# A change to a kernel

A Trainium2 kernel in Tile. Each change is traced through the code before it is run; then its result is given, and at the end why.

## The inputs

From the reference program:

~~~python
D_MODEL = 1024
BATCH = 1
SEQ = 1024
DEPTH = 1
SSM_EXPAND = 2
SSM_D_INNER = SSM_EXPAND * D_MODEL
SSM_HEADDIM = 64
SSM_HEADS = SSM_D_INNER // SSM_HEADDIM
SSM_GROUPS = 4
SSM_HEADS_PER_GROUP = SSM_HEADS // SSM_GROUPS
SSM_STATE = 128
SSM_CONV = 4
SSM_CHUNK = 128
SSM_CONV_DIM = SSM_D_INNER + 2 * SSM_GROUPS * SSM_STATE
SSM_DT_MIN = 0.001
SSM_DT_MAX = 0.1
ATTN_HEADS = 16
ATTN_KV_HEADS = 2
ATTN_HEADDIM = 64
ATTN_GROUP = ATTN_HEADS // ATTN_KV_HEADS
WINDOW = 128
REL_BUCKETS = 32
REL_MAX_DIST = 128
D_FF = 2816
FFN_CONV = 3
DEEPNORM_ALPHA = (2.0 * DEPTH) ** 0.25
DEEPNORM_BETA = (8.0 * DEPTH) ** -0.25
LN_EPS = 1e-5
RMS_EPS = 1e-5
Z_COLS = SSM_D_INNER
XBC_COLS = SSM_CONV_DIM
DT_COLS = SSM_HEADS
Q_COLS = ATTN_HEADS * ATTN_HEADDIM
KV_COLS = ATTN_KV_HEADS * ATTN_HEADDIM
GATE_COLS = 2 * D_MODEL
IN_COLS = Z_COLS + XBC_COLS + DT_COLS + Q_COLS + 2 * KV_COLS + GATE_COLS
kernel_name = 'hybrid_ssd_swa_sink_convffn_deepnorm'
~~~

The reference program's inputs, by name, type and shape:

~~~text
x: float32 [1, 1024, 1024]
rel_bias: float32 [32, 16]
w_in: float32 [1, 1024, 8480]
b_gate: float32 [1, 2048]
ssm_conv_w: float32 [1, 4, 3072]
ssm_conv_b: float32 [1, 3072]
ssm_dt_bias: float32 [1, 32]
ssm_a_log: float32 [1, 32]
ssm_d: float32 [1, 32]
ssm_norm_w: float32 [1, 2048]
attn_sinks: float32 [1, 16]
w_branch_ssm: float32 [1, 2048, 1024]
w_branch_attn: float32 [1, 1024, 1024]
w_mix_out: float32 [1, 1024, 1024]
ln1_g: float32 [1, 1024]
ln1_b: float32 [1, 1024]
w_up: float32 [1, 1024, 5632]
ffn_conv_w: float32 [1, 3, 5632]
ffn_conv_b: float32 [1, 5632]
w_down: float32 [1, 2816, 1024]
ln2_g: float32 [1, 1024]
ln2_b: float32 [1, 1024]
~~~

## The kernel

This version passes the check below. Parts that the changes do not touch are left out, as marked.

~~~python
import numpy as np
from contextlib import ExitStack
import concourse.bass as bass
import concourse.tile as tile
from concourse import mybir
from concourse._compat import with_exitstack
F32 = mybir.dt.float32
F32R = mybir.dt.float32r
I32 = mybir.dt.int32
AF = mybir.ActivationFunctionType
ALU = mybir.AluOpType
AX = mybir.AxisListType
P = 128
T = 1024
D = 1024
KT = 8
NZ, NXS, NG = 16, 16, 4
NH = 32
NF = 22
TZ, TXS, TB, TC, TQ, TK, TV, TG = 0, 16, 32, 36, 40, 48, 49, 50
LY = 2
EA = 'G'
EL = 'GGGG'
SB = 4
C2 = 3
L0 = 1
LT = 'h'
LF = 1
TT = 'hbbb'
FR = 3
DGS = (1,3)
AN = 3
SL = 4
NP = 1
NE = 2
RR = 5
MG = 6
DL = 7
G3 = 6
GPAT = [1, 0] * 4 + [0] * 8
HOLD = 1
ALPHA = float(2.0 ** 0.25)
NEG = -1.0e30
CHUNKS = (range(0, 6), range(6, 14), range(14, 22))
C_XBC = 0
C_FFN = C_XBC + 24 * 5
C_GB = C_FFN + 44 * 4
C_NW = C_GB + 16
C_D = C_NW + 16
NCOL = C_D + 16
K_ID = 0
K_LE = 128
K_GT = 256
K_UP = 384
K_LAST = 512
NCST = 640
@with_exitstack
def hybrid(ctx: ExitStack, tc: tile.TileContext, xT, xn, win, wdt, wbr, wmix, wup, wdn,
           cols, cst, onehot, relb, dtb, sinks, lnp, out, dbg=None):
    nc = tc.nc
    V, A, PE, G = nc.vector, nc.scalar, nc.tensor, nc.gpsimd
    dbg = dbg or {}
    def f(ap):
        return ap.bitcast(F32)
    cpool = ctx.enter_context(tc.tile_pool(reuse_waits="tile", name="cpool", bufs=1))
    dram = ctx.enter_context(tc.tile_pool(reuse_waits="tile", name="dram", bufs=1, space=bass.MemoryType.DRAM))
    wp = ctx.enter_context(tc.tile_pool(reuse_waits="tile", name="wp", bufs=2))
    rpad = ctx.enter_context(tc.tile_pool(reuse_waits="tile", name="rpad", bufs=1, side="right"))
    rpad.tile([P, 120], F32, name="rpadt")
    colt = cpool.tile([P, NCOL], F32, name="colt")
    onet = cpool.tile([P, 2], F32, name="onet")
    idt = cpool.tile([P, P], F32, name="idt")
    ident = idt
    ysc = [dram.tile([P, T], F32, name=f"ysc{i}") for i in range(24)]
    rsc = [dram.tile([8, P], F32, name=f"rsc{i}") for i in range(4)]
    acd = dram.tile([NH, T], F32, name="acd")
    gsc = [dram.tile([P, T], F32, name=f"gsc{i}") for i in range(16)]
    def col(i):
        return colt[:, i:i + 1]
    def split(raw, hi, lo, eng=None):
        A.copy(hi, raw)
        (eng or V).tensor_tensor(lo, raw, f(hi), ALU.subtract)
    def load_w(src, nm, eng=None):
        raw = wp.tile([P, 1024], F32, tag="wraw", name=f"wraw_{nm}")
        nc.sync.dma_start(raw, src)
        hi = wp.tile([P, 1024], F32R, tag="whi", name=f"whi_{nm}")
        lo = wp.tile([P, 1024], F32R, tag="wlo", name=f"wlo_{nm}")
        split(raw, hi, lo, eng)
        return hi, lo
    def rsqrt(v, y, a):
        V.tensor_scalar(y.bitcast(I32), v.bitcast(I32), 1, None, ALU.logical_shift_right)
        V.tensor_scalar(y.bitcast(I32), y.bitcast(I32), -1, 0x5F3759DF, ALU.mult, ALU.add)
        for _ in range(3):
            V.tensor_tensor(a, y, y, ALU.mult)
            V.tensor_tensor(a, a, v, ALU.mult)
            V.tensor_scalar(a, a, -0.5, 1.5, ALU.mult, ALU.add)
            V.tensor_tensor(y, y, a, ALU.mult)
    def silu_half(h, t):
        A.activation(t, h, AF.Tanh)
        V.scalar_tensor_tensor(h, t, 1.0, h, ALU.add, ALU.mult)
    def conv(p, h, c0, taps):
        A.activation(h, p, AF.Identity, bias=col(c0 + taps), scale=col(c0 + taps - 1))
        for s in range(1, taps):
            V.scalar_tensor_tensor(h[:, s:], p[:, :T - s], col(c0 + taps - 1 - s), h[:, s:],
                                   ALU.mult, ALU.add)
    with ExitStack() as ph1:
        xp = ph1.enter_context(tc.tile_pool(reuse_waits="tile", name="xp", bufs=1))
        cp1 = ph1.enter_context(tc.tile_pool(reuse_waits="tile", name="cp1", bufs=1))
        cstt = cp1.tile([P, NCST], F32, name="cstt")
        xr_ = ExitStack()
        xraw = xr_.enter_context(tc.tile_pool(reuse_waits="tile", name="xraw", bufs=4, side="right"))
        pd = ph1.enter_context(tc.tile_pool(reuse_waits="tile", name="pd", bufs=2, space=bass.MemoryType.PSUM))
        pmx = {}
        def ps(nm):
            return pmx["p"].tile([P, 512], F32, tag="ps", name=nm)
        mle = cstt[:, K_LE:K_LE + P]
        mgt = cstt[:, K_GT:K_GT + P]
        wdr = xraw.tile([P, 256], F32, bufs=1, name="wdr")
# ... lines 119 to 121 left out
        pdt = pd.tile([P, T], F32, tag="pd", name="pdt")
        for k in range(KT):
            raw = xraw.tile([P, 1024], F32, tag="xraw", name=f"xraw{k}")
            (nc.scalar if k % 2 else nc.sync).dma_start(raw, xT[k * P:(k + 1) * P, :])
            h = xp.tile([P, T], F32R, name=f"xh{k}")
            l = xp.tile([P, T], F32R, name=f"xl{k}")
# ... lines 128 to 144 left out
        def dense(i):
            hi, lo = pre.pop(i) if i in pre else load_w(win[i], f"in{i}", G)
            p = pd.tile([P, T], F32, tag="pd", name=f"pd{i}")
            for k in range(KT):
                n = 0
                for w, x in ((hi, xh[k]), (hi, xl[k]), (lo, xh[k])):
                    for q in range(2):
                        PE.matmul(p[:, q * 512:(q + 1) * 512], w[:, k * P:(k + 1) * P],
                                  x[:, q * 512:(q + 1) * 512], start=k == 0 and n == 0,
                                  stop=k == KT - 1 and n == 2)
                    n += 1
            return p
        with ExitStack() as ssm:
            pmx["p"] = ssm.enter_context(tc.tile_pool(reuse_waits="tile", name="pm", bufs=4,
                                                      space=bass.MemoryType.PSUM))
            cp = ssm.enter_context(tc.tile_pool(reuse_waits="tile", name="ssmc", bufs=1))
            dx = ExitStack()
            dtp = dx.enter_context(tc.tile_pool(reuse_waits="tile", name="dtp", bufs=1))
            dtn = cp.tile([P, 256], F32, name="dtn")
            acn = cp.tile([P, 256], F32, name="acn")
            ddec = cp.tile([P, 256], F32, name="ddec")
            cdec = cp.tile([P, 256], F32, name="cdec")
            dts = cp.tile([P, 4], F32, name="dts")
# ... lines 168 to 170 left out
            def tq(nm, dt=F32):
                return dtp.tile([P, 256], dt, name=nm)
# ... lines 173 to 211 left out
            xsp = ssm.enter_context(tc.tile_pool(reuse_waits="tile", name="xsp", bufs=8))
            bcp = ssm.enter_context(tc.tile_pool(reuse_waits="tile", name="bcp", bufs=2))
            sp = ssm.enter_context(tc.tile_pool(reuse_waits="tile", name="sp", bufs=2))
            stp = ssm.enter_context(tc.tile_pool(reuse_waits="tile", name="stp", bufs=5))
            def v3(t):
                return t.rearrange("p (h q) -> p h q", q=64)
            def c3(t):
                return t.rearrange("p (c l) -> p c l", l=P)
            def bch(t, g, c):
                o = c * NH + g * 8
                return t[:, o:o + 8].unsqueeze(2).to_broadcast([P, 8, 64])
            tb, tcc, txs = {}, {}, {}
            def xbc(i, pool, tag, nm):
                h = pool.tile([P, T], F32, tag=tag, name=nm)
                conv(dense(i + TXS), h, C_XBC + 5 * i, 4)
                t = sp.tile([P, T], F32, tag="tmp", name="t_" + nm)
                silu_half(h, t)
                return h
            def load_b(g):
                tb[g] = xbc(16 + g, bcp, "bT", f"bT{g}")
            def load_c(g):
                tcc[g] = xbc(20 + g, bcp, "cT", f"cT{g}")
            def load_xs(g, i):
                txs[g, i] = xbc(4 * g + i, xsp, "xs", f"xs{g}_{i}")
            S = {}
            def prep(g, hf):
                bT, cT = tb[g], tcc[g]
                if hf == 0:
                    st = stp.tile([P, 512], F32, tag="st", name=f"st{g}_0")
# ... lines 241 to 244 left out
                pc = ps("pc")
# ... lines 246 to 248 left out
                cbm = sp.tile([P, 512], F32, tag="cbm", name="cbm")
                V.tensor_tensor(c3(cbm), c3(pc), mle.unsqueeze(1).to_broadcast([P, 4, P]), ALU.mult)
                pb = ps("pb")
                for j, c in enumerate(ch):
                    PE.transpose(pb[:, j * P:(j + 1) * P], bT[:, c * P:(c + 1) * P], ident)
                bn = sp.tile([P, 512], F32, tag="bn", bufs=1, name="bn")
                A.copy(bn, pb)
                xdts, sts = [], []
                for j, c in enumerate(ch):
# ... lines 258 to 260 left out
                    xdt = sp.tile([P, 512], F32, tag="xdt", bufs=5, name="xdt")
# ... lines 262 to 264 left out
                    if c < 7:
                        xdd = sp.tile([P, 512], F32, tag="xdd", name="xdd")
# ... lines 267 to 269 left out
                        ns = stp.tile([P, 512], F32, tag="st", name=f"st{g}_{c + 1}")
# ... lines 271 to 275 left out
            def unit(g, hf, i):
                cbm, xdts, sts, ch = S["cbm"], S["xdts"], S["sts"], S["ch"]
                h0 = 8 * g + 2 * i
                m = sp.tile([P, 2, 512], F32, tag="m", bufs=3, name="m")
                nc.sync.dma_start(m, bass.AP(acd.tensor, acd.offset + h0 * T + hf * 512,
                                             [[0, P], [T, 2], [1, 512]]))
                ee = sp.tile([P, 512], F32, tag="ee", name="ee")
# ... lines 283 to 286 left out
                V.tensor_tensor(m4, m4, ah.unsqueeze(3).to_broadcast([P, 2, 4, P]), ALU.subtract)
                V.tensor_scalar(m, m, 0.0, None, ALU.min)
                A.activation(m, m, AF.Exp)
                V.tensor_tensor(m, m, cbm.unsqueeze(1).to_broadcast([P, 2, 512]), ALU.mult)
                yo = ps("yo")
                for j, c in enumerate(ch):
                    PE.matmul(yo[:, j * P:(j + 1) * P], sts[j][:, i * P:(i + 1) * P],
                              tcc[g][:, c * P:(c + 1) * P], start=True, stop=True)
                xsl = txs[g, i][:, hf * 512:(hf + 1) * 512]
                V.tensor_tensor(ee, yo, ee, ALU.mult)
                V.scalar_tensor_tensor(ee, xsl, col(C_D + 4 * g + i), ee, ALU.mult, ALU.add)
                yd = ps("yd")
                for j in range(4):
                    for hh in range(2):
                        PE.matmul(yd[hh * 64:hh * 64 + 64, j * P:(j + 1) * P],
                                  xdts[j][:, i * P + hh * 64:i * P + hh * 64 + 64],
                                  m[:, hh, j * P:(j + 1) * P], start=True, stop=True)
                V.tensor_tensor(xsl, yd, ee, ALU.add)
            def zgate(g, i):
                x = txs[g, i]
                pz = dense(TZ + 4 * g + i)
                t = sp.tile([P, T], F32, tag="tmp", name="tz")
# ... lines 309 to 311 left out
                if i == 0:
                    S["ss"] = sp.tile([P, T], F32, tag="ss", bufs=1, name="ss")
                    A.activation(S["ss"], x, AF.Square)
                else:
                    A.activation(t, x, AF.Square)
                    V.tensor_tensor(S["ss"], S["ss"], t, ALU.add)
                nc.sync.dma_start(ysc[4 * g + i], x)
            def sums(g):
                pr = ps("pr")
                for t in range(8):
                    PE.matmul(pr[:, 2 * t:2 * t + 2], S["ss"][:, t * P:(t + 1) * P], onet,
                              start=True, stop=True)
                rt = sp.tile([P, 24], F32, tag="rt", name="rt")
                v, y, a_ = rt[:, 0:8], rt[:, 8:16], rt[:, 16:24]
# ... lines 326 to 330 left out
                rw = sp.tile([8, P], F32, tag="rw", name="rw")
                A.copy(rw, pt[:8, :P])
                nc.sync.dma_start(rsc[g], rw)
            def gate(i, pool, tag):
                pg = dense(TG + i)
                t = pool.tile([P, T], F32, tag=tag, name="gt")
                A.activation(t, pg, AF.Tanh, bias=col(C_GB + i), scale=0.5)
                nc.sync.dma_start(gsc[i], t)
# ... lines 339 to 342 left out
            for g in range(NG):
                nx = g + 1 < NG
                fill = [lambda: load_b(g + 1), lambda: load_c(g + 1)] + \
                       [lambda i=i: load_xs(g + 1, i) for i in range(4)] if nx else \
                       [lambda i=i: gate(i, sp, "tmp") for i in range(G3)]
                fill = fill[::-1]
                def go():
                    if fill:
                        fill.pop()()
# ... lines 352 to 362 left out
        onp = ctx.enter_context(tc.tile_pool(reuse_waits="tile", name="onp", bufs=1, side="right"))
        yrp_ = ctx.enter_context(ExitStack())
        yrp = yrp_.enter_context(tc.tile_pool(reuse_waits="tile", name="yrp", bufs=3, side="right"))
        with ExitStack() as att:
            cp = att.enter_context(tc.tile_pool(reuse_waits="tile", name="attc", bufs=1))
            gtp = att.enter_context(tc.tile_pool(reuse_waits="tile", name="gtp", bufs=1, side="right"))
            ap_ = att.enter_context(tc.tile_pool(reuse_waits="tile", name="attw", bufs=2))
            prt = cstt[:, K_UP:K_UP + P].bitcast(I32)
            snk = cp.tile([P, 16], F32, name="snk")
            nc.scalar.dma_start(snk, sinks.partition_broadcast(P))
            negt = cp.tile([P, P], F32, name="negt")
            V.memset(negt, NEG)
            oh = cp.tile([32, P + 16], F32, name="oh")
            nc.scalar.dma_start(oh[:, :P], onehot)
            nc.scalar.dma_start(oh[:, P:], relb)
            pa = att.enter_context(ExitStack())
            pmx["p"] = pa.enter_context(tc.tile_pool(reuse_waits="tile", name="pm1", bufs=4,
                                                     space=bass.MemoryType.PSUM))
            pt = ps("ptt")
            PE.matmul(pt[:16, :P], oh[:, P:], oh[:, :P], start=True, stop=True)
            trow = cp.tile([16, P], F32, name="trow")
            A.copy(trow, pt[:16, :P])
            bsc = dram.tile([16, P, P], F32, name="bsc")
            nc.scalar.dma_start(bsc, trow.unsqueeze(1).to_broadcast([16, P, P]))
            bias = cp.tile([P, 16, P], F32, name="bias")
# ... lines 388 to 390 left out
            k1 = [cp.tile([P, T], F32R, name=f"k1_{v}") for v in range(2)]
            k2 = [cp.tile([P, T], F32R, name=f"k2_{v}") for v in range(2)]
            for v in range(2):
                s_, o_ = slice(64 * v, 64 * v + 64), slice(64 - 64 * v, 128 - 64 * v)
                A.copy(k1[v][s_], pk[s_])
                A.copy(k1[v][o_], pk[s_])
                V.tensor_tensor(k2[v][s_], pk[s_], f(k1[v][s_]), ALU.subtract)
                A.copy(k2[v][o_], f(k2[v][s_]))
            pv = dense(TV)
            vT = ap_.tile([P, T], F32, tag="vT", bufs=1, name="vT")
            A.copy(vT, pv)
            vn = cp.tile([P, T], F32, name="vn")
            for q in range(2):
                pt = ps("pvt")
                for j in range(4):
                    n = 4 * q + j
                    PE.transpose(pt[:, j * P:(j + 1) * P], vT[:, n * P:(n + 1) * P], ident)
                A.copy(vn[:, q * 512:(q + 1) * 512], pt)
            pa.close()
            pma = att.enter_context(tc.tile_pool(reuse_waits="tile", name="pma", bufs=1,
                                                 space=bass.MemoryType.PSUM))
            lastpy = [None]
            gates = list(range(15, G3 - 1, -1))
            for hp in range(8):
                kv = hp // 4
                pq = dense(TQ + hp)
                qs = [ap_.tile([P, T], F32R, tag="qs", bufs=4, name="qs") for _ in range(2)]
                for v in range(2):
                    s_, o_ = slice(64 * v, 64 * v + 64), slice(64 - 64 * v, 128 - 64 * v)
                    A.activation(qs[v][s_], pq[s_], AF.Copy, scale=0.125)
                    V.scalar_tensor_tensor(qs[v][o_], pq[s_], 0.125, f(qs[v][s_]),
                                           ALU.mult, ALU.subtract)
                yat = ap_.tile([P, T], F32, tag="yat", name="yat")
                pprev = [None, None]
                for hf in range(2):
                    pts = []
                    for v in range(2):
                        h = 2 * hp + v
                        s3 = ap_.tile([P, 4, P], F32, tag="s3", bufs=6, name="s3")
                        for b in range(2):
                            psc = pma.tile([P, 512], F32, tag="psc", bufs=2, name="psc")
                            for j in range(2):
                                n = 4 * hf + 2 * b + j
                                n0 = max(n - 1, 0)
                                for w, kk in enumerate((k1[kv], k2[kv])):
                                    PE.matmul(psc[:, j * 256:(j + 1) * 256], qs[v][:, n * P:(n + 1) * P],
                                              kk[:, n0 * P:n0 * P + 256], start=w == 0, stop=w == 1)
                            p4 = psc.rearrange("p (n w k) -> p n w k", n=2, w=2)
                            if hf == 0 and b == 0:
                                A.copy(s3[:, 0, :], p4[:, 0, 0, :])
                                A.copy(s3[:, 1, :], p4[:, 1, 1, :])
                                V.copy_predicated(s3[:, 0, :], prt, negt)
                                V.copy_predicated(s3[:, 1, :], prt, p4[:, 1, 0, :])
                            else:
                                A.copy(s3[:, 2 * b:2 * b + 2, :], p4[:, :, 1, :])
                                V.copy_predicated(s3[:, 2 * b:2 * b + 2, :],
                                                  prt.unsqueeze(1).to_broadcast([P, 2, P]), p4[:, :, 0, :])
                        V.tensor_tensor(s3, s3, bias[:, h:h + 1, :].to_broadcast([P, 4, P]), ALU.add)
                        mx = ap_.tile([P, 16], F32, tag="mx", bufs=4, name="mx")
                        V.tensor_reduce(mx[:, 0:4], s3, AX.X, ALU.max)
                        V.tensor_scalar(mx[:, 0:4], mx[:, 0:4], snk[:, h:h + 1], None, ALU.max)
                        G.tensor_tensor(s3, s3, mx[:, 0:4].unsqueeze(2).to_broadcast([P, 4, P]), ALU.subtract)
                        A.activation(s3, s3, AF.Exp)
# ... lines 454 to 458 left out
                        ptp = pma.tile([P, 512], F32, tag="ptp", bufs=1, name="ptp")
                        for j in range(4):
                            PE.transpose(ptp[:, j * P:(j + 1) * P], s3[:, j, :], ident)
                        pcur = ap_.tile([P, 512], F32, tag="pcur", bufs=3, name="pcur")
                        pprv = ap_.tile([P, 512], F32, tag="pprv", bufs=3, name="pprv")
# ... lines 464 to 468 left out
                    py = pma.tile([P, 512], F32, tag="py", bufs=1, name="py")
                    for j in range(4):
                        n = 4 * hf + j
                        for v in range(2):
                            o = py[64 * v:64 * v + 64, j * P:(j + 1) * P]
                            vc = n * P + 64 * kv
                            lastpy[0] = PE.matmul(o, vn[:, vc:vc + 64], pts[v][0][:, j * P:(j + 1) * P],
                                      start=True, stop=n == 0)
                            if n:
                                PE.matmul(o, vn[:, vc - P:vc - P + 64], pts[v][1][:, j * P:(j + 1) * P],
                                          start=False, stop=True)
                    A.copy(yat[:, hf * 512:(hf + 1) * 512], py)
                    for _ in range(GPAT[2 * hp + hf]):
                        gate(gates.pop(), gtp, "gt")
                nc.sync.dma_start(ysc[16 + hp], yat)
            while len(gates) > HOLD:
                gate(gates.pop(), gtp, "gt")
            with tc.issue_after(lastpy[0].ins):
                while gates:
                    gate(gates.pop(), gtp, "gt")
# ... lines 489 to 493 left out
    if "stop1" in dbg:
        return
    hps = ctx.enter_context(ExitStack())
    sps = ctx.enter_context(ExitStack())
    tts = ctx.enter_context(ExitStack())
    hp_ = hps.enter_context(tc.tile_pool(reuse_waits="tile", name="hp", bufs=1))
    def layernorm(r, tp, lnt, parts=1, spare=False):
        st = tp.tile([P, 12], F32, tag="lnst", name="lnst")
        V.bn_stats(st[:, 0:6], r[:, 0:512])
        V.bn_stats(st[:, 6:12], r[:, 512:1024])
        mv = tp.tile([P, 8], F32, tag="lnmv", name="lnmv")
        V.bn_aggr(mv[:, 0:2], st)
        v, y, a = mv[:, 2:3], mv[:, 3:4], mv[:, 4:5]
        n = D // parts
        sl = [slice(i * n, (i + 1) * n) for i in range(parts)]
        nm = mv[:, 5:6]
        V.tensor_scalar(nm, mv[:, 0:1], -1.0, None, ALU.mult)
        for q in range(2):
            s_ = slice(q * 512, (q + 1) * 512)
            A.activation(r[:, s_], r[:, s_], AF.Identity, bias=nm)
            G.tensor_tensor(r[:, s_], r[:, s_], lnt[0][:, s_], ALU.mult)
        V.tensor_scalar(v, mv[:, 1:2], 1e-5, None, ALU.add)
        V.tensor_scalar(y.bitcast(I32), v.bitcast(I32), 1, None, ALU.logical_shift_right)
        V.tensor_scalar(y.bitcast(I32), y.bitcast(I32), -1, 0x5F3759DF, ALU.mult, ALU.add)
        for _ in range(3):
            V.scalar_tensor_tensor(a, y, y, v, ALU.mult, ALU.mult)
            V.tensor_scalar(a, a, -0.5, 1.5, ALU.mult, ALU.add)
            V.tensor_tensor(y, y, a, ALU.mult)
        for s_ in sl:
            if spare:
                A.activation(r[:, s_], r[:, s_], AF.Copy, scale=y)
                G.tensor_tensor(r[:, s_], r[:, s_], lnt[1][:, s_], ALU.add)
            else:
                V.scalar_tensor_tensor(r[:, s_], r[:, s_], y, lnt[1][:, s_], ALU.mult, ALU.add)
            yield s_
    hh_ = [hp_.tile([P, KT, 512], F32R, name=f"hh{q}") for q in range(2)]
    hl_ = [hp_.tile([P, KT, 512], F32R, name=f"hl{q}") for q in range(2)]
    hsc = [dram.tile([P, D], F32, name=f"hsc{t}") for t in range(8)]
    asc = [dram.tile([len(c), P, T], F32, name=f"asc{n}") for n, c in enumerate(CHUNKS)]
    bp_ = ctx.enter_context(ExitStack())
    bp = bp_.enter_context(tc.tile_pool(reuse_waits="tile", name="bp", bufs=8, side="right"))
    wm = []
    def load_mix():
        k = len(wm)
        raw = yp.tile([P, T], F32, tag="rr", bufs=1, name="mraw") if k < RR else \
            wp.tile([P, 1024], F32, tag="wraw", name="mraw")
        nc.sync.dma_start(raw, wmix[k * P:(k + 1) * P, :])
        tag = "ba" if k % 2 else "bs"
        hi = bp.tile([P, D], F32R, tag=tag, name=f"mh{k}")
        lo = bp.tile([P, D], F32R, tag=tag, name=f"ml{k}")
        split(raw, hi, lo, G if k < MG else V)
        wm.append((hi, lo))
    with ExitStack() as ph2:
        pds = [ph2.enter_context(tc.tile_pool(reuse_waits="tile", name=f"pdd{v}", bufs=2, space=bass.MemoryType.PSUM))
               for v in range(2)]
        yp = ph2.enter_context(tc.tile_pool(reuse_waits="tile", name="yp", bufs=4))
        res = {}
        yset = {}
        def load_y(c):
            ys = yset[c] = []
            if c < 4:
                rr = onp.tile([P, T], F32, tag="on", name="rr") if c == 0 else \
                    yp.tile([P, T], F32, tag="rr", bufs=1, name="rr")
                nc.sync.dma_start(rr, bass.AP(rsc[c].tensor, rsc[c].offset, [[0, P], [1, T]]))
            for k in range(4):
                raw = yrp.tile([P, 1024], F32, tag="yraw", name="yraw")
# ... lines 560 to 562 left out
                h = yp.tile([P, T], F32R, tag="yh", name="yh")
                l = yp.tile([P, T], F32R, tag="yl", name="yl")
                split(raw, h, l)
                ys.append((h, l))
        load_y(0)
        for c in range(6):
            which = "a" if c >= 4 else "s"
            ys = yset[c]
            for d2 in range(4):
                if d2 == LY and c < 5:
                    load_y(c + 1)
                hi, lo = load_w(wbr[c, d2], "br")
                for dd in range(2):
                    d = 2 * d2 + dd
                    p = pds[1 - dd].tile([P, T], F32, tag="pd", name="pbr")
                    for k in range(4):
                        o = dd * 512 + k * P
                        n = 0
                        for w, x in ((hi, ys[k][0]), (hi, ys[k][1]), (lo, ys[k][0])):
                            for q in range(2):
                                PE.matmul(p[:, q * 512:(q + 1) * 512], w[:, o:o + P],
                                          x[:, q * 512:(q + 1) * 512], start=k == 0 and n == 0,
                                          stop=k == 3 and n == 2)
                            n += 1
                    if c in (0, 4):
                        r = bp.tile([P, T], F32, tag="b" + which, name=f"b{which}{d}")
                        res[which, d] = r
                        A.copy(r, p)
                    elif c < 5:
                        r = res[which, d]
                        V.tensor_tensor(r, r, p, ALU.add)
                    if c == 3:
                        gt = yrp.tile([P, 1024], F32, tag="yraw", name="graw")
                        nc.sync.dma_start(gt, gsc[d])
                        V.scalar_tensor_tensor(r, gt, 1.0, r, ALU.add, ALU.mult)
                    if c == 5:
                        r = res["a", d]
                        gt = yrp.tile([P, 1024], F32, tag="yraw", name="graw")
                        nc.sync.dma_start(gt, gsc[d + 8])
                        if d < DL:
                            V.tensor_tensor(r, r, p, ALU.add)
                            V.scalar_tensor_tensor(r, gt, 1.0, r, ALU.add, ALU.mult)
                            G.tensor_tensor(r, r, res["s", d], ALU.add)
                        else:
                            V.scalar_tensor_tensor(r, gt, 1.0, r, ALU.add, ALU.mult)
                            G.tensor_tensor(r, r, res["s", d], ALU.add)
                            V.scalar_tensor_tensor(gt, gt, 1.0, p, ALU.add, ALU.mult)
                        for q in range(2):
                            s_ = slice(q * 512, (q + 1) * 512)
                            if d >= DL:
                                V.tensor_tensor(r[:, s_], r[:, s_], gt[:, s_], ALU.add)
                            split(r[:, s_], hh_[q][:, d, :], hl_[q][:, d, :])
                        if "mg" in dbg:
                            nc.sync.dma_start(dbg["mg"][d], r)
# ... lines 617 to 619 left out
    pb = ctx.enter_context(tc.tile_pool(reuse_waits="tile", name="pb", bufs=6, space=bass.MemoryType.PSUM))
    def bank(nm, tag="b"):
        return pb.tile([P, 512], F32, tag=tag, bufs=6 if tag == "b" else 2, name=nm)
    acs = ExitStack()
    accp = acs.enter_context(tc.tile_pool(reuse_waits="tile", name="accp", bufs=1))
    acc = [accp.tile([P, D], F32, name=f"acc{t}") for t in range(8)]
    bop = {}
    for nm, q, o in (("B11", 0, 0), ("B21", 0, 4), ("B22", 1, 4), ("T1", 1, 0)):
        bop[nm] = (hh_[q][:, o:o + 4], hl_[q][:, o:o + 4])
    def prod(nm, a, b, tag="b"):
        p = bank(nm, tag)
        for k in range(4):
            for n, (w, x) in enumerate(((0, 0), (0, 1), (1, 0))):
                PE.matmul(p, a[w][:, k * P:(k + 1) * P], bop[b][x][:, k, :],
                          start=k == 0 and n == 0, stop=k == 3 and n == 2)
        return p
    pairs = {}
    def pair_first(f):
        raw = wp.tile([P, 1024], F32, tag="wraw", name="uraw")
        nc.sync.dma_start(raw, wup[f])
        hi = wp.tile([P, 1024], F32R, tag="whi", name="uhi")
        lo = wp.tile([P, 1024], F32R, tag="wlo", name="ulo")
        split(raw, hi, lo, G if EL[0] == "G" else V)
        pairs[f] = dict(raw=raw, A11=(hi[:, :512], lo[:, :512]), A12=(hi[:, 512:], lo[:, 512:]))
    def pair_p12(f_, which=(1, 2)):
        r = pairs[f_]
        for n in which:
            r[f"p{n}"] = prod(f"p{n}", r[f"A1{n}"], f"B{n}1")
    def pair_s(f_):
        r = pairs[f_]
        raw = r["raw"]
        raw1 = r["raw1"] = sp.tile([P, 1024], F32, name="raw1")
        nc.sync.dma_start(raw1, wup[NF + f_])
        E = G if EA == "G" and f_ else V
        a11, a12, a21, a22 = raw[:, :512], raw[:, 512:], raw1[:, :512], raw1[:, 512:]
        sr = {v: sp.tile([P, 512], F32, tag=f"S{v}", name=f"S{v}") for v in range(1, 5)}
        E.tensor_tensor(sr[1], a21, a22, ALU.add)
        E.tensor_tensor(sr[2], sr[1], a11, ALU.subtract)
        E.tensor_tensor(sr[3], a11, a21, ALU.subtract)
        E.tensor_tensor(sr[4], a12, sr[2], ALU.subtract)
        for v in (4, 2, 3, 1) if f_ < NP else (2, 3, 1, 4):
            h = sp.tile([P, 512], F32R, tag="sh", bufs=SB, name="sh")
            l = sp.tile([P, 512], F32R, tag="sl", bufs=SL, name="sl")
            split(sr[v], h, l, G if EL[1] == "G" and (f_ or L0) else V)
            r[f"S{v}"] = (h, l)
    def pair_p3(f_):
        pairs[f_]["p3"] = prod("p3", pairs[f_]["S4"], "B22", "b" if f_ < NP else "h")
    with ExitStack() as ph2:
        tp = ph2.enter_context(tc.tile_pool(reuse_waits="tile", name="tp", bufs=2))
        lnt = []
        for i in (0, 1):
            lt = tp.tile([P, D], F32, bufs=1, name=f"lnt{i}") if i else onp.tile([P, D], F32, tag="on", name="lnt0")
            nc.sync.dma_start(lt, lnp[i].partition_broadcast(P))
            lnt.append(lt)
        last_t = [None]
        def transpose4(r, o, hs, ls, tag="h"):
            pt = bank("pht", tag)
            for j in range(4):
                last_t[0] = PE.transpose(pt[:, j * P:(j + 1) * P], r[:, o + j * P:o + (j + 1) * P], ident)
            p3 = pt.rearrange("p (k l) -> p k l", l=P)
            A.copy(hs, p3)
            V.tensor_tensor(ls, p3, f(hs), ALU.subtract)
        tsrc = {}
        def combos(t):
            a, b = acc[t], acc[t + 4]
            e = V if t >= C2 else G
            t2 = acc[4][:, 512:] if t == 3 else b[:, 512:]
            e.tensor_tensor(a[:, :512], b[:, :512], a[:, :512], ALU.subtract)
            if t < 3:
# ... lines 689 to 695 left out
        def tcols(v, t, tag="h"):
            h, l = bop[f"T{v}"]
            ts_ = slice(t * P, (t + 1) * P)
            transpose4(tsrc[v, t], 0, h[:, :, ts_], l[:, :, ts_], tag)
        for t in range(8):
            r = acc[t]
            nc.sync.dma_start(r, xn[t * P:(t + 1) * P, :])
            A.activation(r, r, AF.Copy, scale=ALPHA)
            p = [bank("pmix") for _ in range(2)]
            tq, ts_ = t // 4, slice((t % 4) * P, (t % 4 + 1) * P)
            for k in range(KT):
                n = 0
                for x, w in ((hh_, wm[k][0]), (hh_, wm[k][1]), (hl_, wm[k][0])):
                    for q in range(2):
                        PE.matmul(p[q], x[tq][:, k, ts_], w[:, q * 512:(q + 1) * 512],
                                  start=k == 0 and n == 0, stop=k == KT - 1 and n == 2)
                    n += 1
            for q in range(2):
                s_ = slice(q * 512, (q + 1) * 512)
                V.scalar_tensor_tensor(r[:, s_], p[q], 0.5, r[:, s_], ALU.mult, ALU.add)
            if t == 7 and LF:
                for _ in layernorm(r, tp, lnt):
                    pass
            if t == 7:
                bp_.close()
                yrp_.close()
                sp = sps.enter_context(tc.tile_pool(reuse_waits="tile", name="sp", bufs=1, side="right"))
                ttp = tts.enter_context(tc.tile_pool(reuse_waits="tile", name="ttp", bufs=1, side="right"))
                for nm in ("T4", "T2", "T3"):
                    bop[nm] = tuple(ttp.tile([P, 4, 512], F32R, name=f"{nm}{v}") for v in "hl")
                for t_, v in [(t_, v) for t_ in range(3) for v in (2, 3, 4)]:
                    tcols(v, t_, TT[(3 * t_ + v - 2) % len(TT)])
                for f_ in range(NE):
                    pair_first(f_)
                    for n in (1, 2):
                        with tc.issue_after(last_t[0].ins) if 2 * f_ + n > FR else ExitStack():
                            pair_p12(f_, (n,))
                pair_s(0)
            if t < 7 or not LF:
                for _ in layernorm(r, tp, lnt):
                    pass
            if "h1" in dbg:
                nc.sync.dma_start(dbg["h1"][t], r)
            nc.sync.dma_start(hsc[t], r)
            for q in range(tq, 2):
                transpose4(r, q * 512, hh_[tq][:, 4 * q:4 * q + 4, ts_], hl_[tq][:, 4 * q:4 * q + 4, ts_])
# ... lines 742 to 744 left out
        for f_ in range(NP):
            pair_p3(f_)
        combos(3)
        for n, v in enumerate((2, 3, 1, 4)):
            tcols(v, 3, LT[n % len(LT)])
    acs.close()
    wd = {}
    def load_d(f_, eng=None):
        raw = wp.tile([P, 1024], F32, tag="wraw", name="draw")
        nc.sync.dma_start(raw, wdn[f_ * P:(f_ + 1) * P, :])
        pool = dp1 if f_ in CHUNKS[0] or f_ in CHUNKS[2][:6] else dp2
        dh = pool.tile([P, D], F32R, tag="dh", name="dh")
        dl = pool.tile([P, D], F32R, tag="dl", name="dl")
        split(raw, dh, dl, eng)
        wd[f_] = (dh, dl)
    at, adma = {}, []
    def load_a(c, t):
        nf = len(CHUNKS[c])
        ar = wp.tile([P, 8, P], F32, tag="wraw", name="ar")
        ah = wp.tile([P, 8, P], F32R, tag="whi", name="ah")
        al = wp.tile([P, 8, P], F32R, tag="wlo", name="al")
        adma.append(nc.sync.dma_start(ar[:, :nf], asc[c][:, :, t * P:(t + 1) * P].rearrange("f p l -> p f l")))
        split(ar[:, :nf], ah[:, :nf], al[:, :nf])
        return ah, al
    with ExitStack() as ph3:
        fp = ph3.enter_context(tc.tile_pool(reuse_waits="tile", name="fp", bufs=2))
        cs = [fp.tile([P, T], F32, bufs=1, name=f"cs{v}") for v in range(5)]
        def pair(f_):
            if f_ not in pairs:
                pair_first(f_)
            r = pairs[f_]
            if "S4" not in r:
                pair_s(f_)
            a22 = r["raw1"][:, 512:]
            r["A22"] = tuple(fp.tile([P, 512], F32R, tag=f"a22{v}", name=f"a22{v}") for v in "hl")
            split(a22, *r["A22"], G if EL[2] == "G" else V)
            cg, cv, hg, hv, t = cs
            lo_, hi_ = slice(0, 512), slice(512, 1024)
            u2 = fp.tile([P, 512], F32, tag="u2", name="u2")
            if f_ == NF - 1:
                p6, p7 = prod("p6", r["S2"], "T2"), prod("p7", r["S3"], "T3")
                p4 = prod("p4", r["A22"], "T4", "h")
            if "p1" not in r:
                pair_p12(f_)
            A.copy(cg[:, lo_], r["p1"])
            if f_ < NF - 1:
                p6 = prod("p6", r["S2"], "T2")
            V.tensor_tensor(u2, cg[:, lo_], p6, ALU.add)
            V.tensor_tensor(cg[:, lo_], cg[:, lo_], r["p2"], ALU.add)
            if f_ < NF - 1:
                p7 = prod("p7", r["S3"], "T3")
            V.tensor_tensor(cv[:, hi_], u2, p7, ALU.add)
            p5 = prod("p5", r["S1"], "T1")
            V.tensor_tensor(cg[:, hi_], u2, p5, ALU.add)
            if f_ < NF - 1:
                p4 = prod("p4", r["A22"], "T4", "h")
            V.tensor_tensor(cv[:, lo_], cv[:, hi_], p4, ALU.add)
            V.tensor_tensor(cv[:, hi_], cv[:, hi_], p5, ALU.add)
            if "p3" not in r:
                pair_p3(f_)
            V.tensor_tensor(cg[:, hi_], cg[:, hi_], r["p3"], ALU.add)
        def gated(f_):
            cg, cv, hg, hv, t = cs
            conv(cg, hg, C_FFN + 4 * f_, 3)
            silu_half(hg, t)
            conv(cv, hv, C_FFN + 4 * (NF + f_), 3)
            V.tensor_tensor(hg, hg, hv, ALU.mult)
            c = next(n for n, fs in enumerate(CHUNKS) if f_ in fs)
            nc.sync.dma_start(asc[c][f_ - CHUNKS[c][0]], hg)
        for f_ in range(NF):
            pair(f_)
            if f_ < NF - 1:
                gated(f_)
        tts.close()
        dps = ctx.enter_context(ExitStack())
        dp1 = dps.enter_context(tc.tile_pool(reuse_waits="tile", name="dp1", bufs=len(CHUNKS[0]), side="right"))
        at[0, 0] = load_a(0, 0)
        for n, f_ in enumerate(CHUNKS[0]):
            load_d(f_, G if n in DGS else V)
            if n == AN:
                at[0, 1] = load_a(0, 1)
        gated(NF - 1)
    with ExitStack() as ph4:
        hps.close()
        gp = ph4.enter_context(tc.tile_pool(reuse_waits="tile", name="gd", bufs=2))
        acc = [gp.tile([P, D], F32, bufs=1, name=f"out{t}") for t in range(8)]
        gp.tile([P, 80], F32, bufs=1, name="gpad")
        dp2 = ph4.enter_context(tc.tile_pool(reuse_waits="tile", name="dp2", bufs=8))
        lnt = []
        for c, fs in enumerate(CHUNKS):
            nf, last = len(fs), c == len(CHUNKS) - 1
            ahead = () if last else [f_ for f_ in CHUNKS[c + 1] if c == 0 or f_ in CHUNKS[2][:6]]
            if c == 1:
                for i in (2, 3):
                    lt = gp.tile([P, D], F32, bufs=1, name=f"lnt{i}") if i == 3 else \
                        onp.tile([P, D], F32, tag="on", name="lnt2")
                    with tc.issue_after(adma[-1].ins):
                        nc.sync.dma_start(lt, lnp[i].partition_broadcast(P))
                    lnt.append(lt)
            for t in range(8):
                ah, al = at.pop((c, t))
                if t == 0:
                    for f_ in fs:
                        if f_ not in wd:
                            load_d(f_)
                    ws = [wd[f_] for f_ in fs]
                nt = (c, t + 1) if t < 7 else (c + 1, 0)
                if nt[0] < len(CHUNKS) and nt not in at:
                    at[nt] = load_a(*nt)
                if c == 0:
                    with tc.issue_after(adma[-1].ins):
                        nc.sync.dma_start(acc[t], hsc[t])
                if t < len(ahead):
                    load_d(ahead[t])
                p = [bank("pdn") for _ in range(2)]
                todo = [(j, n, q) for j in range(nf) for n in range(3) for q in range(2)]
                if last and t == 7:
                    todo.sort(key=lambda o: o[2])
                for j, n, q in todo:
                    x, w = ((ah, ws[j][0]), (ah, ws[j][1]), (al, ws[j][0]))[n]
                    PE.matmul(p[q], x[:, j], w[:, q * 512:(q + 1) * 512], start=j == 0 and n == 0,
                              stop=j == nf - 1 and n == 2)
                for q in range(2):
                    s_ = slice(q * 512, (q + 1) * 512)
                    if c == 0:
                        V.scalar_tensor_tensor(acc[t][:, s_], acc[t][:, s_], ALPHA, p[q], ALU.mult, ALU.add)
                    else:
                        V.tensor_tensor(acc[t][:, s_], acc[t][:, s_], p[q], ALU.add)
                if last:
                    for s_ in layernorm(acc[t], gp, lnt, 2 if t >= 6 else 1, t < 5):
                        nc.sync.dma_start(out[t * P:(t + 1) * P, s_], acc[t][:, s_])
def rel_onehot():
    rel = (-np.arange(128)) % 128
    nb, mx, md = 32, 16, 128
    nf = np.maximum(rel, 1).astype(np.float32)
    large = mx + (np.log(nf / np.float32(mx)) / np.float32(np.log(md / mx)) * np.float32(nb - mx)).astype(np.int32)
    large = np.minimum(large, nb - 1)
    b = np.where(rel < mx, rel, large)
    return (np.arange(nb)[:, None] == b[None, :]).astype(np.float32)
def layout(i):
    c = np.ascontiguousarray
    a = {}
    x = np.asarray(i["x"])[0]
    a["xT"] = c(x.T)
    a["xn"] = c(x)
    w = np.asarray(i["w_in"])[0]
    z, xbc = 2048, 3072
    wd = w[:, z + xbc:z + xbc + 32]
    wr = np.concatenate([w[:, :z + xbc], w[:, z + xbc + 32:]], axis=1)
    a["win"] = c(wr.reshape(8, 128, 66, 128).transpose(2, 1, 0, 3)).reshape(66, 128, 1024)
    a["wdt"] = c(wd.reshape(8, 128, 32).transpose(1, 0, 2)).reshape(128, 256)
    wb = np.concatenate([np.asarray(i["w_branch_ssm"])[0], np.asarray(i["w_branch_attn"])[0]], axis=0)
    a["wbr"] = c(wb.reshape(6, 4, 128, 4, 2, 128).transpose(0, 3, 2, 4, 1, 5)).reshape(6, 4, 128, 1024)
    a["wmix"] = c(np.asarray(i["w_mix_out"])[0])
    wu = np.asarray(i["w_up"])[0]
    a["wup"] = c(wu.reshape(8, 128, 44, 128).transpose(2, 1, 0, 3)).reshape(44, 128, 1024)
    a["wdn"] = c(np.asarray(i["w_down"])[0])
    cols = []
    cw = np.asarray(i["ssm_conv_w"])[0].reshape(4, 24, 128)
    cb = np.asarray(i["ssm_conv_b"])[0].reshape(1, 24, 128)
    cols.append(np.concatenate([cw, cb], 0).transpose(2, 1, 0).reshape(128, 120))
    fw = np.asarray(i["ffn_conv_w"])[0].reshape(3, 44, 128)
    fb = np.asarray(i["ffn_conv_b"])[0].reshape(1, 44, 128)
    cols.append(np.concatenate([fw, fb], 0).transpose(2, 1, 0).reshape(128, 176))
    cols.append(np.asarray(i["b_gate"])[0].reshape(16, 128).T)
    cols.append(np.asarray(i["ssm_norm_w"])[0].reshape(16, 128).T)
    cols.append(np.repeat(np.asarray(i["ssm_d"])[0], 64).reshape(16, 128).T)
    a["cols"] = c(np.concatenate(cols, axis=1))
    r = np.arange(128)
    cst = np.zeros((128, NCST), np.float32)
    cst[:, K_ID:K_ID + 128] = np.eye(128)
    cst[:, K_LE:K_LE + 128] = r[None, :] >= r[:, None]
    cst[:, K_GT:K_GT + 128] = r[None, :] < r[:, None]
    cst[127, K_LAST:K_LAST + 128] = 1
    cst[:, K_UP:K_UP + 128] = r[None, :] > r[:, None]
    a["cst"] = cst
    a["onehot"] = rel_onehot()
    a["relb"] = c(np.asarray(i["rel_bias"]))
    a["dtb"] = c(np.tile(np.stack([np.asarray(i["ssm_dt_bias"])[0], np.asarray(i["ssm_a_log"])[0]], axis=1), (4, 1)))
    a["sinks"] = c(np.asarray(i["attn_sinks"])[0])
    a["lnp"] = c(np.stack([np.asarray(i[k])[0] for k in ("ln1_g", "ln1_b", "ln2_g", "ln2_b")]))
    return a
_ORDER = ["xT", "xn", "win", "wdt", "wbr", "wmix", "wup", "wdn", "cols", "cst", "onehot",
          "relb", "dtb", "sinks", "lnp"]
def kernel(**inputs):
    import concourse.bacc as bacc
    from concourse.bass_utils import run_bass_kernel_spmd
    arrays = layout(inputs)
    nc = bacc.Bacc("TRN2", target_bir_lowering=False, num_devices=1)
    args = [nc.dram_tensor("in_" + n, arrays[n].shape, mybir.dt.from_np(arrays[n].dtype),
                           kind="ExternalInput").ap() for n in _ORDER]
    o = nc.dram_tensor("out", (T, D), F32, kind="ExternalOutput").ap()
    with tile.TileContext(nc, schedule_with_timeline_sim=True) as tc:
        hybrid(tc, *args, o)
    r = run_bass_kernel_spmd(nc, [{"in_" + n: arrays[n] for n in _ORDER}], core_ids=[0])
    return r.results[0]["out"].reshape(1, T, D)
~~~

## The check

Each version is built for the chip and then run in the instruction-level simulator with its race detector on. The run must end, and the outputs must be finite and agree with the reference within bounds. A version can fail by a data race, a semaphore race, a deadlock, NaN or inf, wrong values, a read of memory that it has not written, or a refusal by the build. The simulator fills memory that was never written with NaN and refuses most reads of bytes that still belong to an earlier tile. Tile gives a tile its slot at its first write; tiles of one tag take their slots in the order in which the code first writes them, while other ready work may be reordered; a deadlock over slots is found when the kernel is built.

## Change 1, to the kernel above

~~~diff
--- before.py
+++ after.py
@@ -626,12 +626,13 @@
     bop = {}
     for nm, q, o in (("B11", 0, 0), ("B21", 0, 4), ("B22", 1, 4), ("T1", 1, 0)):
         bop[nm] = (hh_[q][:, o:o + 4], hl_[q][:, o:o + 4])
-    def prod(nm, a, b, tag="b"):
-        p = bank(nm, tag)
+    def prod(nm, a, b, tag="b", onto=None):
+        p = bank(nm, tag) if onto is None else onto
         for k in range(4):
             for n, (w, x) in enumerate(((0, 0), (0, 1), (1, 0))):
                 PE.matmul(p, a[w][:, k * P:(k + 1) * P], bop[b][x][:, k, :],
-                          start=k == 0 and n == 0, stop=k == 3 and n == 2)
+                          start=onto is None and k == 0 and n == 0, stop=k == 3 and n == 2,
+                          skip_group_check=onto is not None)
         return p
     pairs = {}
     def pair_first(f):
@@ -641,10 +642,14 @@
         lo = wp.tile([P, 1024], F32R, tag="wlo", name="ulo")
         split(raw, hi, lo, G if EL[0] == "G" else V)
         pairs[f] = dict(raw=raw, A11=(hi[:, :512], lo[:, :512]), A12=(hi[:, 512:], lo[:, 512:]))
-    def pair_p12(f_, which=(1, 2)):
+    def pair_p1(f_):
         r = pairs[f_]
-        for n in which:
-            r[f"p{n}"] = prod(f"p{n}", r[f"A1{n}"], f"B{n}1")
+        r["a"] = prod("pa", r["A11"], "B11")
+        r["p1"] = p1p.tile([P, 512], F32, tag="p1", name="p1")
+        A.copy(r["p1"], r["a"])
+    def pair_p2(f_):
+        prod("pa", pairs[f_]["A12"], "B21", onto=pairs[f_]["a"])
+        pairs[f_]["c11"] = True
     def pair_s(f_):
         r = pairs[f_]
         raw = r["raw"]
@@ -720,6 +725,7 @@
                 bp_.close()
                 yrp_.close()
                 sp = sps.enter_context(tc.tile_pool(reuse_waits="tile", name="sp", bufs=1, side="right"))
+                p1p = sps.enter_context(tc.tile_pool(reuse_waits="tile", name="p1p", bufs=2, side="right"))
                 ttp = tts.enter_context(tc.tile_pool(reuse_waits="tile", name="ttp", bufs=1, side="right"))
                 for nm in ("T4", "T2", "T3"):
                     bop[nm] = tuple(ttp.tile([P, 4, 512], F32R, name=f"{nm}{v}") for v in "hl")
@@ -727,9 +733,9 @@
                     tcols(v, t_, TT[(3 * t_ + v - 2) % len(TT)])
                 for f_ in range(NE):
                     pair_first(f_)
-                    for n in (1, 2):
-                        with tc.issue_after(last_t[0].ins) if 2 * f_ + n > FR else ExitStack():
-                            pair_p12(f_, (n,))
+                for n, (step, f_) in enumerate([(s_, f_) for s_ in (pair_p1, pair_p2) for f_ in range(NE)]):
+                    with tc.issue_after(last_t[0].ins) if n >= FR else ExitStack():
+                        step(f_)
                 pair_s(0)
             if t < 7 or not LF:
                 for _ in layernorm(r, tp, lnt):
@@ -777,32 +783,44 @@
                 pair_s(f_)
             a22 = r["raw1"][:, 512:]
             r["A22"] = tuple(fp.tile([P, 512], F32R, tag=f"a22{v}", name=f"a22{v}") for v in "hl")
-            split(a22, *r["A22"], G if EL[2] == "G" else V)
+            split(a22, *r["A22"], V)
             cg, cv, hg, hv, t = cs
             lo_, hi_ = slice(0, 512), slice(512, 1024)
             u2 = fp.tile([P, 512], F32, tag="u2", name="u2")
             if f_ == NF - 1:
                 p6, p7 = prod("p6", r["S2"], "T2"), prod("p7", r["S3"], "T3")
                 p4 = prod("p4", r["A22"], "T4", "h")
-            if "p1" not in r:
-                pair_p12(f_)
-            A.copy(cg[:, lo_], r["p1"])
-            if f_ < NF - 1:
-                p6 = prod("p6", r["S2"], "T2")
-            V.tensor_tensor(u2, cg[:, lo_], p6, ALU.add)
-            V.tensor_tensor(cg[:, lo_], cg[:, lo_], r["p2"], ALU.add)
-            if f_ < NF - 1:
-                p7 = prod("p7", r["S3"], "T3")
-            V.tensor_tensor(cv[:, hi_], u2, p7, ALU.add)
-            p5 = prod("p5", r["S1"], "T1")
-            V.tensor_tensor(cg[:, hi_], u2, p5, ALU.add)
-            if f_ < NF - 1:
-                p4 = prod("p4", r["A22"], "T4", "h")
-            V.tensor_tensor(cv[:, lo_], cv[:, hi_], p4, ALU.add)
-            V.tensor_tensor(cv[:, hi_], cv[:, hi_], p5, ALU.add)
-            if "p3" not in r:
-                pair_p3(f_)
-            V.tensor_tensor(cg[:, hi_], cg[:, hi_], r["p3"], ALU.add)
+                pair_p1(f_)
+                V.tensor_tensor(u2, r["p1"], p6, ALU.add)
+                pair_p2(f_)
+                V.tensor_tensor(cv[:, hi_], u2, p7, ALU.add)
+                A.copy(cg[:, lo_], r["a"])
+                c = prod("pc", r["S1"], "T1", "h")
+                V.tensor_tensor(cv[:, lo_], cv[:, hi_], p4, ALU.add)
+                V.tensor_tensor(cv[:, hi_], cv[:, hi_], c, ALU.add)
+                V.tensor_tensor(u2, u2, c, ALU.add)
+                p3 = prod("p3", r["S4"], "B22")
+                V.tensor_tensor(cg[:, hi_], u2, p3, ALU.add)
+                return
+            if "a" not in r:
+                pair_p1(f_)
+            b = prod("pb", r["S2"], "T2")
+            V.tensor_tensor(u2, r["p1"], b, ALU.add)
+            if "c11" not in r:
+                pair_p2(f_)
+            A.copy(cg[:, lo_], r["a"])
+            prod("pb", r["S3"], "T3", onto=b)
+            V.tensor_tensor(cv[:, hi_], r["p1"], b, ALU.add)
+            c = prod("pc", r["S1"], "T1", "h")
+            V.tensor_tensor(cv[:, hi_], cv[:, hi_], c, ALU.add)
+            prod("pb", r["A22"], "T4", onto=b)
+            V.tensor_tensor(cv[:, lo_], r["p1"], b, ALU.add)
+            if "p3" in r:
+                V.tensor_tensor(u2, u2, c, ALU.add)
+                V.tensor_tensor(cg[:, hi_], u2, r["p3"], ALU.add)
+            else:
+                prod("pc", r["S4"], "B22", onto=c)
+                V.tensor_tensor(cg[:, hi_], u2, c, ALU.add)
         def gated(f_):
             cg, cv, hg, hv, t = cs
             conv(cg, hg, C_FFN + 4 * f_, 3)
@@ -930,7 +948,7 @@
     import concourse.bacc as bacc
     from concourse.bass_utils import run_bass_kernel_spmd
     arrays = layout(inputs)
-    nc = bacc.Bacc("TRN2", target_bir_lowering=False, num_devices=1)
+    nc = bacc.Bacc("TRN2", target_bir_lowering=False, num_devices=1, dynamic_dma_scratch_size=1024)
     args = [nc.dram_tensor("in_" + n, arrays[n].shape, mybir.dt.from_np(arrays[n].dtype),
                            kind="ExternalInput").ap() for n in _ORDER]
     o = nc.dram_tensor("out", (T, D), F32, kind="ExternalOutput").ap()
~~~

### Trace

1. Hunks in order.
   - `prod` gains `onto`: no new bank, `start` False throughout, `skip_group_check` set.
   - `pair_p12` splits into `pair_p1` (a "b" bank `r["a"]`, copied to an SBUF tile of tag "p1") and `pair_p2` (accumulates onto `r["a"]`).
   - `p1p` is a new right-side pool with 2 slots of 2048 bytes, opened between `sp` and `ttp`.
   - The prefetch loop is reordered: both `pair_p1`, then both `pair_p2`.
   - `pair` is rewritten around banks a, b ("b") and c ("h"); the A22 split's subtract moves from G to V.
   - `dynamic_dma_scratch_size=1024` is passed to Bacc.

2. Is the algebra kept? The old code gives U2=p1+p6, U3=U2+p7, C11=p1+p2, C12=U2+p5+p3, C21=U3+p4, C22=U3+p5.
   - New middle trip, f_=5: `u2 = p1 + b` with b=p6, so u2=U2.
   - Then b becomes p6+p7, and `cv[:, hi_]` is p1+b=U3, plus c=p5, giving C22.
   - Then b becomes p6+p7+p4, and `cv[:, lo_]` is p1+b=C21.
   - c becomes p5+p3, and `cg[:, hi_]` is u2+c=C12. `cg[:, lo_]` takes a=p1+p2.
   All four match, including the plus sign on p4.

3. The branch for f_=0: `"p3" in r` holds because NP=1 ran `pair_p3(0)`. Here u2 becomes U2+p5, then p3 is added: C12. For f_=1, `"a"` and `"c11"` exist and `"p3"` does not, so p3 goes onto c. For f_=21, u2=p1+p6, cv hi=u2+p7=U3, cv lo=U3+p4, cv hi adds c, u2 adds c, and cg hi=u2+p3. These are right too, and `return` skips nothing needed, since `pair_s` and the A22 split precede it.

4. Does `start=False` add or overwrite? The Trainium skill's PSUM page says a matmul without `first_mm` adds where the bit is set, and that any matmul write sets it. The first `prod` into a, b or c writes all 128 partitions and 512 columns, with `start` at k=0, n=0. The `onto` call covers exactly the same [P, 512].
   Could another group's start clear those bits? It clears one whole bank, but every tile of `bank` is [P, 512] F32 = 2048 bytes, one bank by itself. While a lives, no other tile occupies its bank. ACT or VectorE reads do not alter the bits. The sums therefore add.

5. Is a partial sum read before the next group adds to it? For a: `A.copy(r["p1"], r["a"])` is traced before `pair_p2`, so the matmul has a write-after-read dependency on the copy, and `A.copy(cg[:, lo_], r["a"])` has a read-after-write one on `pair_p2`.
   For b: V reads for u2, PE adds S3·T3, V reads into cv hi, PE adds A22·T4, V reads into cv lo. For c: the V read into cv hi precedes `onto=c`. All go through Tile tiles, whose access history yields the waits, and same-bank accesses of two engines are serialized. No raw alias bypasses this. A later matmul corrupting an earlier operand is thus excluded.

6. Slots of "b" (6) and "h" (2), eight banks in all. Prefetch formerly held p1, p2 for two pairs, four banks; now a(0), a(1) hold two, and p3(0) a third. Transposes by `TT` in "b" precede them and are freed by ACT and V reads.
   - f_=2: a(2), b(2) in "b", c(2) in "h". b's later adds wait only on V reads that need p1 and c; c's first write needs an "h" slot whose previous reader is V in pair 0 (c(0)). No cycle.
   - f_=21: p6, p7, a, p3 in "b", with a(20) and b(20) possibly alive: six at most, and the older ones drain independently. "h" takes p4, then c; these replace c(19), c(20), whose final reads do not depend on pair 21.
   No wait chain closes on itself.

7. p1 slots: p1(0), p1(1) fill both; p1(2) takes slot 0 after the cv lo read in pair 0, which precedes it in code. Slot 1 goes likewise to p1(3), and p1(21) reuses p1(19)'s. Each is written whole by `A.copy` before any V read.

8. Does the prefetch reorder disturb wp? `pair_first(0)` and `(1)` fill the two slots of wraw, whi, wlo; the next request comes from `pair_first(2)`, after pair(0) is traced. A12(0) is read by `pair_p2(0)` in prefetch, so its slot can be released. The `issue_after` condition: old 2*f_+n>3 selected only (1,2); new n>=3 selects only `pair_p2(1)`. Its target `last_t` is an earlier transpose, whose completion does not need that product.
   B11 and B21 are views of `hh_[0]`, finished by `transpose4` for t<4. At t=7 both are available.

9. S operands: `sh`, `sl` with 4 slots are made in order 2,3,1,4 and consumed S2, S3, S1, S4, the same order; the f_=0 set is made 4,2,3,1, with S4 consumed first by `pair_p3(0)`. raw1 has one slot; its A22 split is traced before the next `pair_s`. All agree.

10. Operands: VectorE may have only one PSUM input. Every new V op pairs SBUF (p1, u2, cv) with one of b, c, p3, p4, p6 or p7. `split(a22, ..., V)` is SBUF only, starts at partition 0, and lies outside GpSimd's PSUM restriction. ACT copies PSUM to SBUF.

11. Space: p1p adds 4096 bytes. In ph4, if `sp` stays open: constants about 1920, wp 24576, gp about 37344, dp2 65536, dp1 49152, onp 4096, rpad 480, sp 28672 (raw1 4096, S 8192, sh and sl 16384) = 211776; with p1p 215872. The usual usable space of about 208 KiB would be exceeded, but the scratch cut gives about 229376−1024=228352. ph3: 1920+24576+65536+32768+480+4096+28672+4096+49152=211296. The t=7 moment, with accp 32768 and about 4300 for tp, is about 215600 from the printed tiles. All fit below the new limit.

12. Does the smaller scratch break a DMA? Every printed `dma_start` is on `nc.sync` or `nc.scalar`. The Trainium skill's DMA page puts descriptor rings in the SBUF carveout only for GpSimd-issued DMAs; HWDGE has none. Omitted lines cannot be checked.

13. Scope and pool order: `p1p` is assigned in `hybrid`'s own scope before any `pair_p1` call. It enters `sps` after `sp` and before `ttp` enters `tts`, so `tts.close()` pops the top and dp1 stacks above p1p. Inside `pair`, local `b`, `c` shadow nothing used later.

14. Weighing: no fault stands. The riskiest access is `prod("pb", r["A22"], "T4", onto=b)` onto a bank read twice already, closed by the exclusive bank from `bank` and the tracked read `V.tensor_tensor(cv[:, hi_], r["p1"], b, ALU.add)`. Remaining doubt lies in the builder's reception of `skip_group_check` and in the omitted lines. The forecast is a pass.

Verdict before the run: it passes the check (chance of passing: 86 in 100).

### Result

The version passed the check.

## Why change 1 passed

A near version was refused by the build:

~~~text
ValueError: Not enough space for pool "ttp" with 48 kb per partition, max_allocated=0 in MemoryType.SB. There was 45.3125 kb per partition left
  Pool allocated at kernel.py:729
  line 956, in kernel: hybrid(tc, *args, o)
~~~

From that version to this one:

~~~diff
--- before.py
+++ after.py
@@ -949,5 +949,5 @@
     from concourse.bass_utils import run_bass_kernel_spmd
     arrays = layout(inputs)
-    nc = bacc.Bacc("TRN2", target_bir_lowering=False, num_devices=1)
+    nc = bacc.Bacc("TRN2", target_bir_lowering=False, num_devices=1, dynamic_dma_scratch_size=1024)
     args = [nc.dram_tensor("in_" + n, arrays[n].shape, mybir.dt.from_np(arrays[n].dtype),
                            kind="ExternalInput").ap() for n in _ORDER]
~~~

The riskiest point is SBUF space when `ttp` opens at t == 7. `ttp` holds six tiles of [P, 4, 512] at 4 bytes: 6 × 8192 = 49152 bytes, the message's 48 kb. The new `p1p`, two slots of 2048 bytes, opens just before it and takes 4 KiB.

The near version, differing only in `dynamic_dma_scratch_size=1024`, had 45.3125 kb left, 2.6875 KiB short. Without `p1p` the same place has 49.3125 KiB, which is how the earlier kernel fitted.

The Trainium skill's SBUF page takes 16 KiB per partition for DMA-descriptor scratch. If the argument counts bytes per partition, it frees 15 KiB and leaves about 60.3 KiB for `ttp`; that figure was not printed by a run. The deciding rule, that a pool must fit in what remains, comes from the message.

The smaller scratch is harmless on the printed lines: every `dma_start` is on `nc.sync` or `nc.scalar`, and the DMA page places descriptor rings in SBUF only for GpSimd issue.

The sums hold too: each `onto` group covers the same whole bank that a `start` group wrote, and each read between groups is traced before the next matmul.

The trace in hindsight. Step 11 decided it: its t=7 total of about 215600 bytes lies above the old limit of about 208 KiB and below about 228352. The printed tiles recount to 215584, and the message gives 212992 − 46400 + 49152 = 215744 if 208 KiB is usable, so the estimate was close. It named only the later ph4 total as exceeding the old limit, while the build stopped first at `ttp`.

Step 6 slips in one detail that does no harm: the V reads of `b` that its later adds wait for take `r["p1"]` and `b`, and none of them needs `c`. Step 12 left DMAs in omitted lines open, and step 14 left `skip_group_check` open; the pass settles both for the builder and simulator. The chip was not run.

To carry over. When a change adds an SBUF pool and also shrinks the DMA scratch, total the open pools at each later pool opening under both limits, and check any DMA that is issued from GpSimd, whose descriptor rings use that scratch.
